# Layer-norm tail reordered across TensorE, ScalarE and VectorE: mean sums split from square sums, second-half statistics moved earlier, scaling and shift steps re-interleaved

A Trainium2 kernel in raw Bass, reviewed for correctness before it was run.

## The reference

~~~python
import math
import jax, jax.numpy as jnp
from jax import lax
import numpy as np
D_MODEL = 1024
BATCH = 1
SEQ = 512
DEPTH = 2
N_META = 16
N_EVEN = (DEPTH + 1) // 2
N_ODD = DEPTH // 2
S5_WIDTH = D_MODEL // 2
S5_GROUP = 16
S5_GROUPS = S5_WIDTH // S5_GROUP
S5_STATE = 64
S5_DT_MIN = 0.001
S5_DT_MAX = 0.1
SB_HEAD_DIM = 64
SB_WIDTH = D_MODEL // 2
SB_HEADS = SB_WIDTH // SB_HEAD_DIM
SB_BLOCK = 128
HG_WIDTH = D_MODEL
HG_DK = 128
HG_HEADS = HG_WIDTH // HG_DK
HG_DV = HG_WIDTH // HG_HEADS
HG_CHUNK = 64
D_FF = 4 * D_MODEL
IN_AB = S5_WIDTH + 3 * SB_WIDTH
IN_C = 4 * HG_WIDTH
ALPHA = (2.0 * DEPTH) ** 0.25
BETA = (8.0 * DEPTH) ** -0.25
LN_EPS = 1e-5
RMS_EPS = 1e-6
kernel_name = 'hybrid_s5_stickbreak_hgrn2_deepnorm_meta'
def layer_norm(x, g, b):
    xf = x.astype(jnp.float32)
    mu = jnp.mean(xf, axis=-1, keepdims=True)
    var = jnp.mean(jnp.square(xf - mu), axis=-1, keepdims=True)
    return (xf - mu) * lax.rsqrt(var + LN_EPS) * g + b
def s5_mixer(u, lam_re, lam_im, log_dt, b_re, b_im, c_re, c_im, d, w_glu, b_glu):
    bn, seq_len, _ = u.shape
    f32 = jnp.float32
    uf = u.astype(f32).reshape(bn, seq_len, S5_GROUPS, S5_GROUP)
    lam = lax.complex(lam_re.astype(f32), lam_im.astype(f32))
    dt = jnp.exp(log_dt.astype(f32))[:, None]
    lam_bar = jnp.exp(lam * dt)
    b_mat = lax.complex(b_re.astype(f32), b_im.astype(f32))
    b_bar = ((lam_bar - 1.0) / lam)[:, :, None] * b_mat
    bu = jnp.einsum('blgh,gph->blgp', uf.astype(jnp.complex64), b_bar)
    a = jnp.broadcast_to(lam_bar, (1, seq_len) + lam_bar.shape)
    def combine(left, right):
        a_l, s_l = left
        a_r, s_r = right
        return a_r * a_l, a_r * s_l + s_r
    _, states = lax.associative_scan(combine, (a, bu), axis=1)
    c_mat = lax.complex(c_re.astype(f32), c_im.astype(f32))
    y = jnp.real(jnp.einsum('blgp,ghp->blgh', states, c_mat)) + d.astype(f32) * uf
    y = jax.nn.gelu(y.reshape(bn, seq_len, S5_WIDTH))
    return y * jax.nn.sigmoid(y @ w_glu + b_glu)
def _stick_breaking_block(qb, kb, vb, start):
    z = jnp.einsum('bhqd,bhkd->bhqk', qb, kb)
    nq = qb.shape[2]
    nk = kb.shape[2]
    visible = jnp.arange(nk)[None, :] < (start + jnp.arange(nq))[:, None]
    log_keep = jnp.where(visible, jax.nn.log_sigmoid(-z), 0.0)
    later = lax.cumsum(log_keep, axis=3, reverse=True) - log_keep
    w = jnp.where(visible, jnp.exp(jax.nn.log_sigmoid(z) + later), 0.0)
    return jnp.einsum('bhqk,bhkd->bhqd', w, vb)
def stick_breaking_attention(q, k, v):
    bn, seq_len = q.shape[0], q.shape[1]
    f32 = jnp.float32
    q = q.astype(f32).transpose(0, 2, 1, 3) * (SB_HEAD_DIM ** -0.5)
    k = k.astype(f32).transpose(0, 2, 1, 3)
    v = v.astype(f32).transpose(0, 2, 1, 3)
    blocks = [(0, N_META)] + [(N_META + i * SB_BLOCK, SB_BLOCK)
                              for i in range((seq_len - N_META) // SB_BLOCK)]
    outs = [_stick_breaking_block(q[:, :, s:s + n], k[:, :, :s + n], v[:, :, :s + n], s)
            for s, n in blocks]
    o = jnp.concatenate(outs, axis=2)
    return o.transpose(0, 2, 1, 3).reshape(bn, seq_len, SB_HEADS * SB_HEAD_DIM)
def hgrn_lower_bound(gamma, layer):
    p = jax.nn.softmax(gamma.astype(jnp.float32), axis=0)
    return (jnp.cumsum(p, axis=0) - p[0])[layer]
def _to_chunks(t, n_chunks):
    bn, _, nh, dd = t.shape
    return t.reshape(bn, n_chunks, HG_CHUNK, nh, dd).transpose(1, 0, 3, 2, 4)
def hgrn2_mixer(q, f_pre, i_in, g, lb, norm_g):
    bn, seq_len, _ = q.shape
    f32 = jnp.float32
    f = lb + (1.0 - lb) * jax.nn.sigmoid(f_pre.astype(f32))
    log_f = jnp.log(f)
    k = 1.0 - f
    pad = HG_CHUNK - N_META
    n_chunks = (seq_len + pad) // HG_CHUNK
    def heads(t, dd):
        t = t.astype(f32).reshape(bn, seq_len, HG_HEADS, dd)
        return _to_chunks(jnp.pad(t, ((0, 0), (pad, 0), (0, 0), (0, 0))), n_chunks)
    qh, kh, vh, lh = heads(q, HG_DK), heads(k, HG_DK), heads(i_in, HG_DV), heads(log_f, HG_DK)
    causal = jnp.tril(jnp.ones((HG_CHUNK, HG_CHUNK), dtype=bool))
    def step(state, xs):
        qc, kc, vc, lc = xs
        b = jnp.cumsum(lc, axis=2)
        b_last = b[:, :, -1:, :]
        q_dec = qc * jnp.exp(b)
        scores = jnp.einsum('bhtd,bhsd->bhts', q_dec, kc * jnp.exp(-b))
        scores = jnp.where(causal, scores, 0.0)
        o = (jnp.einsum('bhts,bhse->bhte', scores, vc)
             + jnp.einsum('bhtd,bhde->bhte', q_dec, state))
        state = (jnp.exp(b_last[:, :, 0, :])[..., None] * state
                 + jnp.einsum('bhsd,bhse->bhde', kc * jnp.exp(b_last - b), vc))
        return state, o
    s0 = jnp.zeros((bn, HG_HEADS, HG_DK, HG_DV), f32)
    _, o = lax.scan(step, s0, (qh, kh, vh, lh))
    o = o.transpose(1, 0, 3, 2, 4).reshape(bn, seq_len + pad, HG_HEADS, HG_DV)[:, pad:]
    o = o * lax.rsqrt(jnp.mean(jnp.square(o), axis=-1, keepdims=True) + RMS_EPS)
    o = o * norm_g.astype(f32).reshape(HG_HEADS, HG_DV)
    return o.reshape(bn, seq_len, HG_WIDTH) * jax.nn.silu(g.astype(f32))
def setup_inputs(seed: int = 0) -> dict:
    key = jax.random.key(seed)
    ks = jax.random.split(key, 32)
    f32 = jnp.float32
    nrm = lambda k, shape, scale: jax.random.normal(k, shape, f32) * scale
    n_arange = jnp.pi * jnp.arange(S5_STATE, dtype=f32)
    return {
        'x': nrm(ks[0], (BATCH, SEQ, D_MODEL), 1.0),
        'meta': nrm(ks[1], (N_META, D_MODEL), 1.0),
        'w_in_ab': nrm(ks[2], (N_EVEN, D_MODEL, IN_AB), D_MODEL ** -0.5),
        's5_lam_re': -0.5 * jnp.exp(nrm(ks[3], (N_EVEN, S5_GROUPS, S5_STATE), 0.05)),
        's5_lam_im': n_arange + nrm(ks[4], (N_EVEN, S5_GROUPS, S5_STATE), 0.01),
        's5_log_dt': jax.random.uniform(ks[5], (N_EVEN, S5_GROUPS), f32,
                                        minval=math.log(S5_DT_MIN), maxval=math.log(S5_DT_MAX)),
        's5_b_re': nrm(ks[6], (N_EVEN, S5_GROUPS, S5_STATE, S5_GROUP), (2.0 * S5_GROUP) ** -0.5),
        's5_b_im': nrm(ks[7], (N_EVEN, S5_GROUPS, S5_STATE, S5_GROUP), (2.0 * S5_GROUP) ** -0.5),
        's5_c_re': nrm(ks[8], (N_EVEN, S5_GROUPS, S5_GROUP, S5_STATE), S5_STATE ** -0.5),
        's5_c_im': nrm(ks[9], (N_EVEN, S5_GROUPS, S5_GROUP, S5_STATE), S5_STATE ** -0.5),
        's5_d': nrm(ks[10], (N_EVEN, S5_GROUPS, S5_GROUP), 1.0),
        's5_w_glu': nrm(ks[11], (N_EVEN, S5_WIDTH, S5_WIDTH), S5_WIDTH ** -0.5),
        's5_b_glu': nrm(ks[12], (N_EVEN, S5_WIDTH), 0.01),
        'w_out_ab': nrm(ks[13], (N_EVEN, S5_WIDTH + SB_WIDTH, D_MODEL), BETA * (S5_WIDTH + SB_WIDTH) ** -0.5),
        'w_in_c': nrm(ks[14], (N_ODD, D_MODEL, IN_C), D_MODEL ** -0.5),
        'hgrn_gamma': nrm(ks[15], (DEPTH, HG_WIDTH), 0.1),
        'hgrn_norm_g': 1.0 + nrm(ks[16], (N_ODD, HG_WIDTH), 0.01),
        'w_out_c': nrm(ks[17], (N_ODD, HG_WIDTH, D_MODEL), BETA * HG_WIDTH ** -0.5),
        'ln_mix_g': 1.0 + nrm(ks[18], (DEPTH, D_MODEL), 0.01),
        'ln_mix_b': nrm(ks[19], (DEPTH, D_MODEL), 0.01),
        'mlp_w_up': nrm(ks[20], (DEPTH, D_MODEL, D_FF), D_MODEL ** -0.5),
        'mlp_b_up': nrm(ks[21], (DEPTH, D_FF), 0.01),
        'mlp_w_down': nrm(ks[22], (DEPTH, D_FF, D_MODEL), BETA * D_FF ** -0.5),
        'mlp_b_down': nrm(ks[23], (DEPTH, D_MODEL), 0.01),
        'ln_mlp_g': 1.0 + nrm(ks[24], (DEPTH, D_MODEL), 0.01),
        'ln_mlp_b': nrm(ks[25], (DEPTH, D_MODEL), 0.01),
    }
def reference(x, meta, w_in_ab, s5_lam_re, s5_lam_im, s5_log_dt, s5_b_re, s5_b_im, s5_c_re, s5_c_im,
              s5_d, s5_w_glu, s5_b_glu, w_out_ab, w_in_c, hgrn_gamma, hgrn_norm_g, w_out_c,
              ln_mix_g, ln_mix_b, mlp_w_up, mlp_b_up, mlp_w_down, mlp_b_down, ln_mlp_g, ln_mlp_b):
    bn = x.shape[0]
    h = jnp.concatenate([jnp.broadcast_to(meta.astype(x.dtype)[None], (bn, N_META, D_MODEL)), x], axis=1)
    seq_len = h.shape[1]
    for layer in range(DEPTH):
        if layer % 2 == 0:
            e = layer // 2
            proj = h @ w_in_ab[e]
            u = proj[..., :S5_WIDTH]
            qkv = proj[..., S5_WIDTH:].reshape(bn, seq_len, 3, SB_HEADS, SB_HEAD_DIM)
            a_out = s5_mixer(u, s5_lam_re[e], s5_lam_im[e], s5_log_dt[e], s5_b_re[e], s5_b_im[e],
                             s5_c_re[e], s5_c_im[e], s5_d[e], s5_w_glu[e], s5_b_glu[e])
            b_out = stick_breaking_attention(qkv[:, :, 0], qkv[:, :, 1], qkv[:, :, 2])
            mix = jnp.concatenate([a_out, b_out], axis=-1) @ w_out_ab[e]
        else:
            o_idx = layer // 2
            proj = h @ w_in_c[o_idx]
            q, f_pre, i_in, g = jnp.split(proj, 4, axis=-1)
            lb = hgrn_lower_bound(hgrn_gamma, layer)
            mix = hgrn2_mixer(q, f_pre, i_in, g, lb, hgrn_norm_g[o_idx]) @ w_out_c[o_idx]
        h = layer_norm(ALPHA * h + mix, ln_mix_g[layer], ln_mix_b[layer])
        hid = jnp.square(jax.nn.relu(h @ mlp_w_up[layer] + mlp_b_up[layer]))
        h = layer_norm(ALPHA * h + hid @ mlp_w_down[layer] + mlp_b_down[layer],
                       ln_mlp_g[layer], ln_mlp_b[layer])
    return h[:, N_META:, :]
_drawn_inputs = setup_inputs
def setup_inputs(seed=0):
    import zlib
    import numpy as np
    out = dict(_drawn_inputs(seed))
    spreads = {}
    factors = {'meta': 3.853,
     's5_lam_re': 64.0,
     's5_lam_im': 49.28,
     's5_log_dt': 51.136,
     's5_b_re': 64.0,
     's5_b_im': 64.0,
     's5_c_re': 64.0,
     's5_c_im': 64.0,
     's5_b_glu': 59.334,
     'hgrn_gamma': 3.03,
     'hgrn_norm_g': 46.612,
     'ln_mix_g': 3.787,
     'ln_mix_b': 3.706,
     'mlp_b_up': 7.979,
     'mlp_b_down': 22.504,
     'ln_mlp_g': 3.774,
     'ln_mlp_b': 3.601}
    for name, (base, spread) in spreads.items():
        noise = np.random.default_rng([zlib.crc32(name.encode()), seed]).standard_normal(out[name].shape)
        drawn = base * np.exp(spread * noise) if base else spread * noise
        out[name] = __import__('jax').numpy.asarray(drawn.astype(out[name].dtype))
    for name, factor in factors.items():
        out[name] = (out[name] * factor).astype(out[name].dtype)
    return out
~~~

## The kernel before

This version passed the check below.

Parts that the change does not touch are left out, as marked.

~~~python
from contextlib import ExitStack
import concourse.bass as bass
from concourse import mybir
ALU = mybir.AluOpType
ACT = mybir.ActivationFunctionType
F32 = mybir.dt.float32
F32R = mybir.dt.float32r
I32 = mybir.dt.int32
P = 128
D = 1024
KC = D // P
SEQ, NMETA = 512, 16
L = SEQ + NMETA
LH = L // 2
LPAD = 640
LEAD = 112
ALPHA = 4.0 ** 0.25
LN_EPS = 1e-5
RMS_EPS = 1e-6
SLOT = 2048
CH = 4
NCH = L // CH
NBLK = 5
NPAIR = 4
HGC = 9
GATE_MAX = 43.0
MAGIC = 12582912.0
TWO_PI = (6.28125, 0.0019350051879882812, 3.0199159819e-07)
INV_TWO_PI = 0.15915494309189535
RING = 3
STAGES = {}
# ... lines 32 to 44 left out
NSLOTS = _plan()
TOK = {"q0", "q1", "q2", "q3", "g", "out_c", "up10", "down10", "up11", "down11"}
IN_TMP = ["glu", "up00", "down00", "up01", "up10", "down10", "up11"]
LN_STAGE = ["out_ab", "down01", "out_c", "down11"]
IN_HALVES = {("up10", 0), ("up10", 1)}
# ... lines 50 to 59 left out
EMPTIED = _emptied()
FREE = 1
NROWS = 13
BIG = 1.0e30
UNIT_A = 432
UNIT = (UNIT_A, 400, 512)
NUNIT = 6 * NPAIR
class Chain:
    def __init__(self, eng, sem):
        self.eng, self.sem, self.count = eng, sem, 0
    def step(self, ins):
        ins.then_inc(self.sem, 1)
        self.count += 1
    def settle(self):
        self.eng.wait_ge(self.sem, self.count)
def trunk(nc, x, meta, w_in_ab, s5_lam_re, s5_lam_im, s5_log_dt, s5_b_re, s5_b_im, s5_c_re, s5_c_im,
          s5_d, s5_w_glu, s5_b_glu, w_out_ab, w_in_c, hgrn_gamma, hgrn_norm_g, w_out_c,
          ln_mix_g, ln_mix_b, mlp_w_up, mlp_b_up, mlp_w_down, mlp_b_down, ln_mlp_g, ln_mlp_b, out):
    with ExitStack() as ctx:
        def sb(name, shape, dt=F32, where=ctx):
            return where.enter_context(nc.sbuf_tensor(name, shape, dt))
        def sem(name):
            return ctx.enter_context(nc.semaphore(name))
# ... lines 83 to 185 left out
        pb = ctx.enter_context(nc.psum_tensor("pb", [P, 8, 512], F32))
# ... lines 187 to 195 left out
        def width(name):
            return (L - start(name)) // 2
        def part(name, ap, a):
            z_ = start(name) + a * width(name)
            return ap[:, z_:z_ + width(name)]
# ... lines 201 to 206 left out
        def flat(name, ap):
            return ap[:, NMETA:L] if name in TOK else ap
        def ln_bank(name, b):
            return pb[:, b:b + 2, 0:width(name)]
        def ln_part(name, b, a):
            return pb[:, b + a, 0:width(name)]
        rows_in = sem("rows_in")
# ... lines 214 to 328 left out
        def squares(m):
            return sqs[:, :] if m == 0 else tmq[:, m % 2, :]
        def gain_shift(n, m):
            layer, which = divmod(n, 2)
            g, b = 32 * which + 8 * layer + m, 32 * which + 16 + 8 * layer + m
# ... lines 334 to 390 left out
        def _(pool):
# ... lines 392 to 400 left out
            def lows_ln(n):
# ... lines 402 to 418 left out
                if n < 3:
                    for a in range(2):
                        for m in range(KC):
                            pool.wait_ge(ln_out, 16 * n + 8 * a + m + 1)
                            pool.wait_ge(ln_hi, 16 * n + 8 * a + m + 1)
                            pool.tensor_tensor(part(name, hl[:, m, :], a), part(name, h[:, m, :], a),
                                               part(name, hh[:, m, :].bitcast(F32), a), ALU.subtract).then_inc(ready, 1)
            pool.memset(ident[:, :], 0.0).then_inc(consts, 1)
            pool.wait_ge(consts, 1)
# ... lines 428 to 455 left out
            for i in range(NPAIR):
# ... lines 457 to 467 left out
                pool.wait_ge(ge_step, i * 5 + 4)
                pool.tensor_copy(in_chunks(hh[:, i, :]), by_token(y)).then_inc(ge_step, 1)
                pool.wait_ge(ge_step, i * 5 + 5)
                pool.tensor_tensor(in_chunks(hl[:, i, :]), by_token(y), in_chunks(hh[:, i, :].bitcast(F32)),
                                   ALU.subtract).then_inc(y_ready, 1)
            lows("glu")
# ... lines 474 to 498 left out
        def _(pe):
            def arrived(c):
                pe.wait_ge(w_lo, c + 1)
            def products(name, t, c, w0, rh, rl, first, last, hi=True, lo=True):
                lh, ll = wh[:, c % RING, w0:w0 + P], wl[:, c % RING, w0:w0 + P]
                bank = 2 * ((STAGES[name][2] + t) % 2)
                todo = [(lh, rh)] if hi else []
                todo += [(lh, rl)] if lo else []
                todo += [(ll, rh)] if hi else []
                for k, (lhs, rhs) in enumerate(todo):
                    for b, a, z_ in spans(name):
                        mm = pe.matmul(pb[:, bank + b, 0:z_ - a], lhs, rhs[:, a:z_], start=first and hi and k == 0,
                                       stop=last and k == len(todo) - 1)
                return mm
            def products_half(name, t, c, w0, rh, rl, a, first, last, hi=True, lo=True):
                lh, ll = wh[:, c % RING, w0:w0 + P], wl[:, c % RING, w0:w0 + P]
                o = pb[:, 2 * ((STAGES[name][2] + t) % 2) + a, 0:width(name)]
                todo = [(lh, rh)] if hi else []
                todo += [(lh, rl)] if lo else []
                todo += [(ll, rh)] if hi else []
                for k, (lhs, rhs) in enumerate(todo):
                    mm = pe.matmul(o, lhs, part(name, rhs, a), start=first and hi and k == 0, stop=last and k == len(todo) - 1)
                return mm
            def run(name, rh, rl, ready_=None, order=None, cols_=256, kcs=KC, first=0, between=None, norm=None):
# ... lines 523 to 533 left out
                        for n, kc in enumerate(order or range(kcs)):
                            if j == 0 and k == 0 and ready_:
                                pe.wait_ge(*ready_(n))
                            mm = products(name, t, s0 + j, kc * cols_ + k * P, rh[:, kc, :], rl[:, kc, :], n == 0, n == kcs - 1)
                            if between and n < kcs - 1:
                                between(t, n)
                            if norm is not None and t == 4 and n == kcs // 2:
                                guess_mean(name, norm)
                        mm.then_inc(tile_done, 1)
                        if between:
                            between(t, kcs - 1)
            def ones_half(name, b, a, w, src, first, last):
                return pe.matmul(pb[:, b + a, 0:width(name)], w[:, :], part(name, src, a), start=first, stop=last)
            def guess_mean(name, n):
                pe.wait_ge(summed, n + 1)
                for a in range(2):
                    mm = ones_half(name, 4, a, half_w, total, True, True)
                mm.then_inc(ln_mean, 1)
            def first_sums(name, n, a):
                pe.wait_ge(d_summed, n + 1)
                ones_half(name, 6, a, mean_w, total, True, False)
                pe.wait_ge(sq_added, 6 * n + 6)
                pe.wait_ge(centred, 13 * n + 11)
                ones_half(name, 4, a, mean_w, sqs, True, False)
            def last_sum(name, n, a):
                pe.wait_ge(centred, 13 * n + 12 + a)
                ones_half(name, 6, a, mean_w, h[:, 7, :], False, True).then_inc(ln_s1, 1)
            def last_square(name, n, a):
                pe.wait_ge(squared, 9 * n + 8 + a)
                ones_half(name, 4, a, mean_w, tmq[:, 1, :], False, True).then_inc(ln_s2, 1)
            def last_tile(name, n, rh, rl, c, w0, order):
                kcs = len(order)
                for a in range(2):
                    for i, kc in enumerate(order):
                        mm = products_half(name, KC - 1, c, w0(kc), rh[:, kc, :], rl[:, kc, :], a, i == 0, i == kcs - 1)
                        if i == kcs - 1:
                            mm.then_inc(tile_done if a else half_done, 1)
                        if a and i == 0:
                            first_sums(name, n, 0)
                        if a and i == 2:
                            last_sum(name, n, 0)
                        if a and i == 4:
                            last_square(name, n, 0)
                first_sums(name, n, 1)
            def run_after(name, n):
                s0, _, t0, _ = STAGES[name]
                ln = LN_STAGE[n]
                arrived(s0)
                pe.wait_ge(*free_bank(name, 0))
                pe.wait_ge(centred, 13 * n + 12)
                for a in range(2):
                    if a:
                        pe.wait_ge(*free_bank(name, 1))
                    for kc in range(KC + 1):
                        if kc < KC:
                            pe.wait_ge(ln_hi, 16 * n + 8 * a + kc + 1)
                            for k in range(2):
                                products_half(name, k, s0, kc * 256 + k * P, hh[:, kc, :], hl[:, kc, :], a, kc == 0, False,
                                              lo=False)
                        if kc >= 1:
                            pe.wait_ge(ready, 8 + 16 * n + 8 * a + kc)
                            for k in range(2):
                                mm = products_half(name, k, s0, (kc - 1) * 256 + k * P, hh[:, kc - 1, :], hl[:, kc - 1, :], a,
                                                   False, kc == KC, hi=False)
                                if a and kc == KC:
                                    mm.then_inc(tile_done, 1)
                        if a == 0 and kc == 2:
                            last_sum(ln, n, 1)
                        if a == 0 and kc == 4:
                            last_square(ln, n, 1)
                run(name, hh, hl, first=1)
            def run_tok(name, starts, pieces=None):
                s0, slots, t0, _ = STAGES[name]
                per = len(starts)
                for j in range(slots):
                    c = s0 + j
                    arrived(c)
                    for k, (a, rows) in enumerate(starts):
                        pe.wait_ge(*free_bank(name, j * per + k))
                        o = pb[0:rows, 2 * ((t0 + j * per + k) % 2), 0:256]
                        for kc in range(KC):
                            w = slice(kc * 256, (kc + 1) * 256)
                            pe.matmul(o, hh[:, kc, a:a + rows], wh[:, c % RING, w], start=kc == 0, stop=False)
                            pe.matmul(o, hh[:, kc, a:a + rows], wl[:, c % RING, w], start=False, stop=False)
                            mm = pe.matmul(o, hl[:, kc, a:a + rows], wh[:, c % RING, w], start=False, stop=kc == KC - 1)
                        mm.then_inc(tile_done, 1)
                        if pieces:
                            pieces(k)
            def mlp(layer, n):
                for half in range(2):
                    if half == 0:
                        run_after(f"up{layer}0", n)
                    else:
                        run(f"up{layer}1", hh, hl)
                    seen = 16 * (2 * layer + half)
                    run(f"down{layer}{half}", hidh, hidl, lambda k: (hid_ready, seen + k + 1), cols_=P, kcs=16,
# ... lines 630 to 647 left out
            pe.wait_ge(xt_res, 16)
            run("uqk", hh, hl, lambda n: (ready, n + 1))
            pe.wait_ge(bc_in, 16 * 6)
            for ri in range(2):
# ... lines 652 to 857 left out
            def mean_squares(i):
                pe.wait_ge(o_out, i * 2 + 2)
                pe.matmul(pb[:, 4, :], rms_w[:, :], sqs[:, 16:L], start=True, stop=True).then_inc(ms_done, 1)
            def pair(p):
                a, b = 2 * p - 2, 2 * p - 1
# ... lines 863 to 877 left out
                else:
                    if p == 1:
                        pe.wait_ge(consts, 5)
                    keys(a)
                    run(f"f{p}", hh, hl, between=in_f)
                run(f"q{p}", hh, hl, between=in_q)
                run_tok(f"i{p}", [(0, NMETA)] + [(NMETA + t * P, P) for t in range(4)], in_i)
            def in_g(t, n):
# ... lines 886 to 896 left out
            keys(6)
            run("g", hh, hl, between=in_g)
            s0 = STAGES["out_c"][0]
            arrived(s0)
# ... lines 901 to 904 left out
                for k in range(2):
                    mm = products("out_c", k, s0, kc * 256 + k * P, mh[:, kc, :], ml[:, kc, :], kc == 0, kc == KC - 1)
                    if kc == KC - 1:
                        mm.then_inc(tile_done, 1)
            run("out_c", mh, ml, first=1, norm=2)
            mlp(1, 2)
            def turn(kc, t):
                return pe.transpose(pb[:, out_bank(t, kc // 4), (kc % 4) * P:(kc % 4 + 1) * P],
                                    h[:, kc, NMETA + t * P:NMETA + (t + 1) * P], ident[:, :])
            for a in range(2):
                for kc in range(KC):
                    pe.wait_ge(ln_out, 48 + 8 * a + kc + 1)
                    if a and kc == 4:
                        pe.wait_ge(ot_copied_act, 2)
                    for t in (2 * a, 2 * a + 1):
                        mm = turn(kc, t)
                        if kc % 4 == 3:
                            mm.then_inc(ot_done, 1)
                    if a == 0 and kc == 2:
                        last_sum("down11", 3, 1)
                    if a == 0 and kc == 4:
                        last_square("down11", 3, 1)
        @block.scalar
        def _(act):
            me = Chain(act, act_self)
            exp_ln = "natural_log_exp_and_others"
            act.preload_act_table_set(exp_ln)
            def high(c):
                if c < NSLOTS:
                    act.wait_ge(w_in[c % RING], 16 * (c // RING + 1))
                    act.activation(wh[:, c % RING, :], raw[:, c % RING, :], ACT.Copy).then_inc(w_hi, 1)
            def run(name, empty):
                s0, slots, t0, tiles = STAGES[name]
                per = tiles // slots
                for t in range(tiles):
                    act.wait_ge(tile_done, t0 + t + 1)
                    empty(t, dense(name, t), (t0 + t) % 2).then_inc(emptied_by["act"], 1)
                    if (t + 1) % per == 0:
                        high(s0 + t // per + 2)
            for k, src in enumerate([ln_mix_g, ln_mix_b, ln_mlp_g, ln_mlp_b]):
# ... lines 945 to 958 left out
            for kc in range(KC):
                act.wait_ge(xt_res, 2 * (kc + 1))
                act.activation(hh[:, kc, :], h[:, kc, :], ACT.Copy).then_inc(xt_hi, 1)
                if kc == 3:
                    high(0)
# ... lines 964 to 1053 left out
            def outputs(i):
                act.wait_ge(pv_done, 6 * i + 6)
                act.activation(hh[:, i + 4, 16:L], pb[:, 7 - i % 2, :], ACT.Copy).then_inc(o_hi, 1)
            def gelu_gate(i):
                act.wait_ge(ge_in, i + 1)
                me.step(act.activation(ge[:, :], ga[:, :], ACT.Exp, scale=-2.0 * 0.7978845608028654))
                me.settle()
                me.step(act.activation(ge[:, :], ge[:, :], ACT.Ln, bias=1.0))
                me.settle()
                act.activation(ge[:, :], ge[:, :], ACT.Exp, scale=-1.0).then_inc(ge_gate, 1)
            def softplus_0():
                act.wait_ge(z0_ready, 2)
                softplus_part(w0[:, :, :], pb[:, 6, 0:P].rearrange("p (a b) -> p a b", a=2)).then_inc(l0_ready, 1)
            for g in range(NUNIT):
# ... lines 1068 to 1076 left out
                if g == 7:
                    act.wait_ge(pv0_done, 1)
                    act.activation(hh[:, 4:8, 0:NMETA], pb[:, 6, 256:256 + 4 * NMETA].rearrange("p (a b) -> p a b", a=4),
                                   ACT.Copy).then_inc(o_hi, 1)
                if i and n == 2:
# ... lines 1082 to 1086 left out
            outputs(NPAIR - 1)
            def into_tmp(name, func, bias=None):
                first = tmp_before(name)
                def into(t, ap):
                    return hcols(name, ap) if (name, t) in IN_HALVES else cols(name, ap)
                def empty(t, o, par):
                    act.wait_ge(tmp_free, first + t + 1)
                    if bias is None:
                        return act.activation(into(t, tmp[:, par, :]), o, func)
                    return act.activation(into(t, tmp[:, par, :]), o, func, bias=bias(t))
                return empty
            s0, _, t0, per = STAGES["glu"]
            for m in range(per):
                e = tmp[:, (t0 + m) % 2, :]
                act.wait_ge(*emptied("glu", m))
                me.step(act.activation(e, e, ACT.Exp, scale=-1.0))
                me.settle()
                me.step(act.activation(e, e, ACT.Ln, bias=1.0))
                me.settle()
                act.activation(e, e, ACT.Exp, scale=-1.0).then_inc(gate_ready, 1)
            high(s0 + 2)
            for m in range(4):
                act.wait_ge(glu_out, m + 1)
                act.activation(in_chunks(hh[:, m, :]), by_token(uqk[:, m, :]), ACT.Copy).then_inc(mix_hi, 1)
            def guess_inv_sqrt(x_, o, ready_, n):
                act.wait_ge(ready_, n)
                me.step(act.activation(o, x_, ACT.Ln))
                me.settle()
                act.activation(o, o, ACT.Exp, scale=-0.5).then_inc(guessed, 1)
            def run_ln(n):
                name = LN_STAGE[n]
                s0, slots, t0, tiles = STAGES[name]
                per = tiles // slots
                def square(m):
                    act.wait_ge(centred, 13 * n + (m + 1 if m < 4 else m + 5))
                    if m >= 2:
                        act.wait_ge(sq_added, 6 * n + m - 2)
                    act.activation(flat(name, squares(m)), flat(name, h[:, m, :]), ACT.Square).then_inc(squared, 1)
                def last_square(a):
                    act.wait_ge(centred, 13 * n + 12 + a)
                    act.wait_ge(sq_added, 6 * n + 5)
                    act.activation(part(name, tmq[:, 1, :], a), part(name, h[:, 7, :], a), ACT.Square).then_inc(squared, 1)
                def square_of_mean(a):
                    act.wait_ge(ln_s1, 2 * n + 1 + a)
                    act.activation(part(name, sqs[:, :], a), ln_part(name, 6, a), ACT.Square).then_inc(s1_squared, 1)
                def guess(a):
                    guess_inv_sqrt(part(name, total[:, :], a), part(name, tmq[:, 0, :], a), var_out, 2 * n + 1 + a)
                for t in range(KC - 1):
                    if t == 4:
                        for m in range(4):
                            square(m)
                    if t >= 4:
                        square(t)
                    if (t + 1) % per == 0:
                        high(s0 + t // per + 2)
                high(s0 + slots + 1)
                last_square(0)
                square_of_mean(0)
                guess(0)
                for a in range(2):
                    for m in range(KC):
                        if a == 0 and m == 6:
                            guess(1)
                        act.wait_ge(scaled, 16 * n + 8 * a + m + 1)
                        _, b = gain_shift(n, m)
                        hm = part(name, h[:, m, :], a)
                        if n < 3:
                            act.activation(part(name, hh[:, m, :], a), hm, ACT.Identity, bias=b).then_inc(ln_hi, 1)
                        act.activation(hm, hm, ACT.Identity, bias=b).then_inc(ln_out, 1)
                        if a == 0 and m == 2:
                            last_square(1)
                        if a == 0 and m == 3:
                            square_of_mean(1)
                        if n == 3 and a and 1 <= m < 5:
                            copy_out((m - 1) % 2, (m - 1) // 2)
                if n == 3:
                    for g in range(2):
                        copy_out(2, g)
            def copy_out(t, g):
                act.wait_ge(ot_done, {(0, 0): 1, (1, 0): 2, (0, 1): 3, (1, 1): 4, (2, 0): 5, (2, 1): 7}[t, g])
                act.activation(o_tok[:, t, 512 * g:512 * (g + 1)], pb[:, out_bank(t, g), :], ACT.Copy).then_inc(ot_copied_act, 1)
            run_ln(0)
            def mlp(layer):
                for half in range(2):
                    c0 = 64 + 32 * layer + 16 * half
                    run(f"up{layer}{half}", into_tmp(f"up{layer}{half}", ACT.Relu, lambda t: cols_a[:, c0 + t:c0 + t + 1]))
                    if half == 0:
                        run(f"down{layer}0", into_tmp(f"down{layer}0", ACT.Identity,
                                                      lambda t: cols_b[:, 32 + 8 * layer + t:32 + 8 * layer + t + 1]))
                run_ln(2 * layer + 1)
            mlp(0)
            def f_gate(n):
                e = tmp[:, n % 2, :]
                act.wait_ge(*emptied(f"f{n // 2}", n % 2))
                me.step(act.activation(e, e, ACT.Exp, scale=-1.0))
                me.settle()
                me.step(act.activation(e, e, ACT.Ln, bias=1.0))
                me.settle()
                me.step(act.activation(e, e, ACT.Exp, scale=-1.0))
                me.settle()
                act.activation(lf[:, :], e, ACT.Ln, bias=lbp[:, 5, n:n + 1],
                               scale=lbp[:, 6, n:n + 1]).then_inc(f_ln, 1)
            def f_decay(n):
# ... lines 1190 to 1197 left out
            def take_o(i):
                act.wait_ge(o_done, i + 1)
                act.wait_ge(normed, i)
                act.activation(sqs[:, 16:L], pb[:, 5, :], ACT.Square).then_inc(o_out, 1)
                act.activation(total[:, 16:L], pb[:, 5, :], ACT.Copy).then_inc(o_out, 1)
            def guess(i):
                guess_inv_sqrt(sg[:, 16:L], rg[:, 16:L], ms_out, i + 1)
# ... lines 1205 to 1272 left out
        def _(dve):
            me = Chain(dve, dve_self)
            TT, TS, STT = dve.tensor_tensor, dve.tensor_scalar, dve.scalar_tensor_tensor
# ... lines 1276 to 1280 left out
            for kc in range(KC + 1):
# ... lines 1282 to 1291 left out
                if kc >= 1:
                    dve.wait_ge(xt_res, 2 * kc)
                    dve.wait_ge(xt_hi, kc)
                    TT(hl[:, kc - 1, :], h[:, kc - 1, :], hh[:, kc - 1, :].bitcast(F32), ALU.subtract).then_inc(ready, 1)
            dve.wait_ge(rows_t, 1)
            me.step(dve.tensor_copy(cols_a[:, :], pb[:, 4, 0:P]))
# ... lines 1298 to 1346 left out
            PR, PI = (lambda k: pw[:, 0, :, k]), (lambda k: pw[:, 1, :, k])
# ... lines 1348 to 1377 left out
            def powers_times(o, k1, srcr, srci, neg, done):
# ... lines 1379 to 1386 left out
                if neg:
                    line1 = o[:, 1].rearrange("p a b c -> p (a b c)")
                    STT(line1, line1, -1.0, t.rearrange("p a b c -> p (a b c)"), ALU.mult, ALU.subtract).then_inc(done, 1)
                else:
                    TT(o[:, 1], o[:, 1], t, ALU.add).then_inc(done, 1)
# ... lines 1392 to 1431 left out
            def outputs(q):
                dve.wait_ge(y_done, q + 1)
                y = halves(uqk[:, q, :])
                STT(y, y, cols_b[:, 52 + q:53 + q], pb[:, 6:8, 0:LH], ALU.mult, ALU.add).then_inc(s5_y, 1)
            xr, xi = pb[:, 0:4, 0:NCH], pb[:, 0:4, NCH:2 * NCH]
            va, vb, vc, vd = (vq[:, k] for k in range(4))
# ... lines 1438 to 1462 left out
            def soft(g):
# ... lines 1464 to 1466 left out
                if g >= 6:
                    dve.wait_ge(acc_ready, g - 3)
                STT(sp[:, n, 0:c], pb[:, n, 0:c], 0.0, al[:, g % 2, 0:c], ALU.max, ALU.add).then_inc(sp_ready, 1)
            def later_a(g, hd):
                a, o = sp[:, hd, :], lb[:, hd, :]
                dve.wait_ge(sp_ready, g + 1)
                me.step(TT(o, a[:, 288:432], a[:, 16:160], ALU.add))
                me.settle()
                TT(o[:, P:144], o[:, P:144], a[:, 0:16], ALU.add).then_inc(later_ready, 1)
            def later_b(g, i, hd):
# ... lines 1477 to 1481 left out
            def outputs_low(i):
                dve.wait_ge(o_hi, i + 2)
                TT(hl[:, i + 4, 16:L], pb[:, 7 - i % 2, :], hh[:, i + 4, 16:L].bitcast(F32),
                   ALU.subtract).then_inc(o_evac, 1)
            def soft_0():
                dve.wait_ge(l0_ready, 1)
                STT(sp0[:, :, :], pb[:, 6, 0:P].rearrange("p (a b) -> p a b", a=2), 0.0, w0[:, :, :], ALU.max,
                    ALU.add).then_inc(sp0_ready, 1)
            for g in range(NUNIT):
# ... lines 1491 to 1501 left out
                if g == 7:
                    dve.wait_ge(o_hi, 1)
                    TT(hl[:, 4:8, 0:NMETA], pb[:, 6, 256:256 + 4 * NMETA].rearrange("p (a b) -> p a b", a=4),
                       hh[:, 4:8, 0:NMETA].bitcast(F32), ALU.subtract).then_inc(o_evac, 1)
                if i and n == 3:
                    outputs_low(i - 1)
# ... lines 1508 to 1520 left out
            for m in range(4):
                dve.wait_ge(mix_hi, m + 1)
                TT(in_chunks(hl[:, m, :]), by_token(uqk[:, m, :]), in_chunks(hh[:, m, :].bitcast(F32)),
                   ALU.subtract).then_inc(mix_ready, 1)
            def residual(name):
                _, _, t0, tiles = STAGES[name]
                for t in range(tiles):
                    hm = flat(name, h[:, t, :])
                    wait_tile(name, t)
                    STT(hm, hm, ALPHA, flat(name, tmp[:, (t0 + t) % 2, :]), ALU.mult, ALU.add).then_inc(tmp_free, 1)
            def inv_sqrt(guess, x_, t, o, n):
                dve.wait_ge(guessed, n)
                step(TT(t, guess, guess, ALU.mult))
                step(STT(t, t, -0.5, x_, ALU.mult, ALU.mult))
                step(STT(o, t, 1.5, guess, ALU.add, ALU.mult))
            def layer_norm(n, scale):
                name = LN_STAGE[n]
                t0 = STAGES[name][2]
                tot, tops = hcols(name, total[:, :]), ln_bank(name, 6)
                def hm(m):
                    return hcols(name, h[:, m, :])
                for t in range(4):
                    hc = cols(name, h[:, t, :])
                    dve.wait_ge(tile_done, t0 + t + 1)
                    me.step(STT(hc, hc, scale, dense(name, t), ALU.mult, ALU.add))
                    me.settle()
                    dve.sem_inc(emptied_by["dve"], 1)
                    if t == 1:
                        step(TT(tops, hm(0), hm(1), ALU.add))
                    if t == 2:
                        step(TT(tops, tops, hm(2), ALU.add))
                    if t == 3:
                        TT(tot, tops, hm(3), ALU.add).then_inc(summed, 1)
                dve.wait_ge(ln_mean, n + 1)
                for m in range(4):
                    TT(hm(m), hm(m), ln_bank(name, 4), ALU.subtract).then_inc(centred, 1)
                for m in range(4, KC):
                    STT(hm(m), hm(m), scale, ln_bank(name, 4), ALU.mult, ALU.subtract).then_inc(centred, 1)
                dve.wait_ge(centred, 13 * n + 8)
                step(TT(tops, hm(0), hm(1), ALU.add))
                step(TT(tops, tops, hm(2), ALU.add))
                step(TT(tops, tops, hm(3), ALU.add))
                for t in range(4, KC - 1):
                    hc = cols(name, h[:, t, :])
                    dve.wait_ge(tile_done, t0 + t + 1)
                    TT(hc, hc, dense(name, t), ALU.add).then_inc(centred, 1)
                    dve.wait_ge(centred, 13 * n + t + 5)
                    dve.sem_inc(emptied_by["dve"], 1)
                    if t < KC - 2:
                        step(TT(tops, tops, hm(t), ALU.add))
                    else:
                        TT(tot, tops, hm(t), ALU.add).then_inc(d_summed, 1)
                def last_add(a):
                    dve.wait_ge(tile_done if a else half_done, t0 + KC if a else n + 1)
                    h7 = part(name, h[:, 7, :], a)
                    TT(h7, h7, pb[:, 2 + a, 0:width(name)], ALU.add).then_inc(centred, 1)
                    if a:
                        dve.wait_ge(centred, 13 * n + 13)
                        dve.sem_inc(emptied_by["dve"], 1)
                def variance(a):
                    dve.wait_ge(s1_squared, 2 * n + 1 + a)
                    dve.wait_ge(ln_s2, 2 * n + 1 + a)
                    STT(part(name, total[:, :], a), ln_part(name, 4, a), LN_EPS, part(name, sqs[:, :], a), ALU.add,
                        ALU.subtract).then_inc(var_out, 1)
                def settle_mean(m, a):
                    hp = part(name, h[:, m, :], a)
                    me.step(TT(hp, hp, ln_part(name, 6, a), ALU.subtract))
                last_add(0)
                variance(0)
                for a in range(2):
                    for m in range(3):
                        settle_mean(m, a)
                    inv_sqrt(part(name, tmq[:, 0, :], a), part(name, total[:, :], a), part(name, tmq[:, 1, :], a),
                             ln_part(name, 4, a), 2 * n + 1 + a + (8 if n >= 2 else 0))
                    for m in range(KC):
                        if m + 2 > 2 and m + 2 < KC:
                            settle_mean(m + 2, a)
                        me.settle()
                        g, _ = gain_shift(n, m)
                        hp = part(name, h[:, m, :], a)
                        STT(hp, hp, g, ln_part(name, 4, a), ALU.mult, ALU.mult).then_inc(scaled, 1)
                        if a == 0 and m == 2:
                            last_add(1)
                        if a == 0 and m == 5:
                            variance(1)
            def hidden(name):
                t0 = STAGES[name][2]
                freed = 2 + tmp_before(name)
                for t in range(16):
                    par = (t0 + t) % 2
                    a, r = flat(name, tmq[:, par, :]), flat(name, tmp[:, par, :])
                    wait_tile(name, t)
                    me.step(TT(a, r, r, ALU.mult))
                    TT(flat(name, hidh[:, t, :]), r, r, ALU.mult).then_inc(tmp_free, 1)
                    me.settle()
                    dve.wait_ge(tmp_free, freed + t + 1)
                    TT(flat(name, hidl[:, t, :]), a, flat(name, hidh[:, t, :].bitcast(F32)), ALU.subtract).then_inc(hid_ready, 1)
            def mlp(layer):
                hidden(f"up{layer}0")
                residual(f"down{layer}0")
                hidden(f"up{layer}1")
                layer_norm(2 * layer + 1, 1.0)
            layer_norm(0, ALPHA)
# ... lines 1624 to 1628 left out
            me.step(dve.memset(same[:, :], 1.0))
            me.settle()
            step(dve.memset(keep[:, 0:1], 0.0))
            step(dve.memset(keep[:, 16:L].rearrange("p (c j) -> p c j", j=64)[:, :, 0:1], 0.0))
# ... lines 1633 to 1641 left out
            def f_keys(n):
                dve.wait_ge(f_exp, n * 2 + 2)
                me.settle()
                TT(kd[:, n, :], tmp[:, n % 2, :], tmq[:, n % 2, :], ALU.mult).then_inc(f_kd, 1)
                step(dve.tensor_copy(elast[:, n, :], qd[:, n, 15:L:64]))
# ... lines 1647 to 1663 left out
            def states(i):
                dve.wait_ge(kv_done, i + 1)
                dve.tensor_copy(st[:, 0, :], pb[:, 4, 0:P]).then_inc(states_ready, 1)
                for c in range(1, 8):
                    k = (c - 1) // 2
                    dve.wait_ge(states_ready, 8 * i + c)
                    STT(st[:, c, :], st[:, c - 1, :], elast[:, i, c:c + 1], pb[:, 6 + (c + 1) % 2, k * P:(k + 1) * P],
                        ALU.mult, ALU.add).then_inc(states_ready, 1)
            def take_ms(i):
                dve.wait_ge(ms_done, i + 1)
                TS(sg[:, 16:L], pb[:, 4, :], RMS_EPS, None, ALU.add).then_inc(ms_out, 1)
            def finish(i):
                dve.wait_ge(ms_out, i + 1)
                inv_sqrt(rg[:, 16:L], sg[:, 16:L], on[:, i, 16:L], sg[:, 16:L], i + 5)
                dve.wait_ge(o_out, 2 * i + 2)
                TT(on[:, i, 16:L], sg[:, 16:L], total[:, 16:L], ALU.mult).then_inc(normed, 1)
            def g_clamp(n):
                dve.wait_ge(*emptied("g", n))
                TS(tmq[:, n % 2, 16:L], tmp[:, n % 2, 16:L], -GATE_MAX, None, ALU.max).then_inc(g_clamped, 1)
            def gate(n):
# ... lines 1684 to 1688 left out
                if n >= 2:
                    dve.wait_ge(mix_ready, 4 + n - 1)
                STT((bc, lf)[n % 2][:, 16:L], on[:, n, 16:L], cols_b[:, 72 + n:73 + n], e, ALU.mult, ALU.mult).then_inc(ho, 1)
            for p in range(NPAIR):
                a, b = 2 * p - 2, 2 * p - 1
# ... lines 1694 to 1737 left out
_INS = ['x', 'meta', 'w_in_ab', 's5_lam_re', 's5_lam_im', 's5_log_dt', 's5_b_re', 's5_b_im', 's5_c_re', 's5_c_im',
        's5_d', 's5_w_glu', 's5_b_glu', 'w_out_ab', 'w_in_c', 'hgrn_gamma', 'hgrn_norm_g', 'w_out_c',
        'ln_mix_g', 'ln_mix_b', 'mlp_w_up', 'mlp_b_up', 'mlp_w_down', 'mlp_b_down', 'ln_mlp_g', 'ln_mlp_b']
def kernel(**inputs):
# ... lines 1742 to 1747 left out
    for name in _INS:
        a = _np.ascontiguousarray(inputs[name])
        arrays[f"in_{name}"] = a
        args.append(nc.dram_tensor(f"in_{name}", a.shape, _mybir.dt.from_np(a.dtype), kind="ExternalInput").ap())
    args.append(nc.dram_tensor("out_h", (1, SEQ, D), F32, kind="ExternalOutput").ap())
# ... lines 1753 to 1756 left out
~~~

## The change

The change shortens the serial tail of each of the four layer norms. TensorE now finishes a half's mean before its sum of squares, so VectorE can begin subtracting the mean while the squares are still being reduced. The second half's statistics are issued at the end of the last tile instead of inside the next stage. VectorE derives the sum of the four centred chunks from the earlier total and the guessed mean, and ScalarE writes `hh` one chunk ahead of the in-place shift so that the next matmuls start sooner.

~~~diff
--- before.py
+++ after.py
@@ -548,11 +548,12 @@
                 pe.wait_ge(summed, n + 1)
                 for a in range(2):
                     mm = ones_half(name, 4, a, half_w, total, True, True)
                 mm.then_inc(ln_mean, 1)
-            def first_sums(name, n, a):
+            def first_sum(name, n, a):
                 pe.wait_ge(d_summed, n + 1)
                 ones_half(name, 6, a, mean_w, total, True, False)
+            def first_squares(name, n, a):
                 pe.wait_ge(sq_added, 6 * n + 6)
                 pe.wait_ge(centred, 13 * n + 11)
                 ones_half(name, 4, a, mean_w, sqs, True, False)
             def last_sum(name, n, a):
@@ -568,17 +569,21 @@
                         mm = products_half(name, KC - 1, c, w0(kc), rh[:, kc, :], rl[:, kc, :], a, i == 0, i == kcs - 1)
                         if i == kcs - 1:
                             mm.then_inc(tile_done if a else half_done, 1)
                         if a and i == 0:
-                            first_sums(name, n, 0)
+                            first_sum(name, n, 0)
+                        if a and i == 1:
+                            last_sum(name, n, 0)
                         if a and i == 2:
-                            last_sum(name, n, 0)
-                        if a and i == 4:
+                            first_squares(name, n, 0)
+                        if a and i == 3:
                             last_square(name, n, 0)
-                first_sums(name, n, 1)
+                first_sum(name, n, 1)
+                first_squares(name, n, 1)
+                last_sum(name, n, 1)
+                last_square(name, n, 1)
             def run_after(name, n):
                 s0, _, t0, _ = STAGES[name]
-                ln = LN_STAGE[n]
                 arrived(s0)
                 pe.wait_ge(*free_bank(name, 0))
                 pe.wait_ge(centred, 13 * n + 12)
                 for a in range(2):
@@ -596,12 +601,8 @@
                                 mm = products_half(name, k, s0, (kc - 1) * 256 + k * P, hh[:, kc - 1, :], hl[:, kc - 1, :], a,
                                                    False, kc == KC, hi=False)
                                 if a and kc == KC:
                                     mm.then_inc(tile_done, 1)
-                        if a == 0 and kc == 2:
-                            last_sum(ln, n, 1)
-                        if a == 0 and kc == 4:
-                            last_square(ln, n, 1)
                 run(name, hh, hl, first=1)
             def run_tok(name, starts, pieces=None):
                 s0, slots, t0, _ = STAGES[name]
                 per = len(starts)
@@ -919,12 +920,8 @@
                     for t in (2 * a, 2 * a + 1):
                         mm = turn(kc, t)
                         if kc % 4 == 3:
                             mm.then_inc(ot_done, 1)
-                    if a == 0 and kc == 2:
-                        last_sum("down11", 3, 1)
-                    if a == 0 and kc == 4:
-                        last_square("down11", 3, 1)
         @block.scalar
         def _(act):
             me = Chain(act, act_self)
             exp_ln = "natural_log_exp_and_others"
@@ -1127,9 +1124,9 @@
                     act.wait_ge(sq_added, 6 * n + 5)
                     act.activation(part(name, tmq[:, 1, :], a), part(name, h[:, 7, :], a), ACT.Square).then_inc(squared, 1)
                 def square_of_mean(a):
                     act.wait_ge(ln_s1, 2 * n + 1 + a)
-                    act.activation(part(name, sqs[:, :], a), ln_part(name, 6, a), ACT.Square).then_inc(s1_squared, 1)
+                    act.activation(part(name, total[:, :], a), ln_part(name, 6, a), ACT.Square).then_inc(s1_squared, 1)
                 def guess(a):
                     guess_inv_sqrt(part(name, total[:, :], a), part(name, tmq[:, 0, :], a), var_out, 2 * n + 1 + a)
                 for t in range(KC - 1):
                     if t == 4:
@@ -1139,25 +1136,35 @@
                         square(t)
                     if (t + 1) % per == 0:
                         high(s0 + t // per + 2)
                 high(s0 + slots + 1)
+                def hi(m, a):
+                    act.wait_ge(scaled, 16 * n + 8 * a + m + 1)
+                    _, b = gain_shift(n, m)
+                    act.activation(part(name, hh[:, m, :], a), part(name, h[:, m, :], a), ACT.Identity,
+                                   bias=b).then_inc(ln_hi, 1)
+                def shifted(m, a):
+                    act.wait_ge(scaled, 16 * n + 8 * a + m + 1)
+                    _, b = gain_shift(n, m)
+                    hm = part(name, h[:, m, :], a)
+                    act.activation(hm, hm, ACT.Identity, bias=b).then_inc(ln_out, 1)
                 last_square(0)
                 square_of_mean(0)
                 guess(0)
+                last_square(1)
+                square_of_mean(1)
                 for a in range(2):
                     for m in range(KC):
-                        if a == 0 and m == 6:
+                        if n < 3:
+                            hi(m, a)
+                        else:
+                            shifted(m, a)
+                        if n < 3 and m >= 1:
+                            shifted(m - 1, a)
+                        if n < 3 and m == KC - 1:
+                            shifted(m, a)
+                        if a == 0 and m == 3:
                             guess(1)
-                        act.wait_ge(scaled, 16 * n + 8 * a + m + 1)
-                        _, b = gain_shift(n, m)
-                        hm = part(name, h[:, m, :], a)
-                        if n < 3:
-                            act.activation(part(name, hh[:, m, :], a), hm, ACT.Identity, bias=b).then_inc(ln_hi, 1)
-                        act.activation(hm, hm, ACT.Identity, bias=b).then_inc(ln_out, 1)
-                        if a == 0 and m == 2:
-                            last_square(1)
-                        if a == 0 and m == 3:
-                            square_of_mean(1)
                         if n == 3 and a and 1 <= m < 5:
                             copy_out((m - 1) % 2, (m - 1) // 2)
                 if n == 3:
                     for g in range(2):
@@ -1556,21 +1563,21 @@
                     TT(hm(m), hm(m), ln_bank(name, 4), ALU.subtract).then_inc(centred, 1)
                 for m in range(4, KC):
                     STT(hm(m), hm(m), scale, ln_bank(name, 4), ALU.mult, ALU.subtract).then_inc(centred, 1)
                 dve.wait_ge(centred, 13 * n + 8)
-                step(TT(tops, hm(0), hm(1), ALU.add))
-                step(TT(tops, tops, hm(2), ALU.add))
-                step(TT(tops, tops, hm(3), ALU.add))
-                for t in range(4, KC - 1):
+                def add(t):
                     hc = cols(name, h[:, t, :])
                     dve.wait_ge(tile_done, t0 + t + 1)
                     TT(hc, hc, dense(name, t), ALU.add).then_inc(centred, 1)
                     dve.wait_ge(centred, 13 * n + t + 5)
                     dve.sem_inc(emptied_by["dve"], 1)
-                    if t < KC - 2:
-                        step(TT(tops, tops, hm(t), ALU.add))
-                    else:
-                        TT(tot, tops, hm(t), ALU.add).then_inc(d_summed, 1)
+                add(4)
+                step(STT(tops, ln_bank(name, 4), -4.0, tot, ALU.mult, ALU.add))
+                step(TT(tops, tops, hm(4), ALU.add))
+                add(5)
+                step(TT(tops, tops, hm(5), ALU.add))
+                add(6)
+                TT(tot, tops, hm(6), ALU.add).then_inc(d_summed, 1)
                 def last_add(a):
                     dve.wait_ge(tile_done if a else half_done, t0 + KC if a else n + 1)
                     h7 = part(name, h[:, 7, :], a)
                     TT(h7, h7, pb[:, 2 + a, 0:width(name)], ALU.add).then_inc(centred, 1)
@@ -1579,31 +1586,46 @@
                         dve.sem_inc(emptied_by["dve"], 1)
                 def variance(a):
                     dve.wait_ge(s1_squared, 2 * n + 1 + a)
                     dve.wait_ge(ln_s2, 2 * n + 1 + a)
-                    STT(part(name, total[:, :], a), ln_part(name, 4, a), LN_EPS, part(name, sqs[:, :], a), ALU.add,
+                    STT(part(name, total[:, :], a), ln_part(name, 4, a), LN_EPS, part(name, total[:, :], a), ALU.add,
                         ALU.subtract).then_inc(var_out, 1)
                 def settle_mean(m, a):
                     hp = part(name, h[:, m, :], a)
                     me.step(TT(hp, hp, ln_part(name, 6, a), ALU.subtract))
-                last_add(0)
-                variance(0)
-                for a in range(2):
-                    for m in range(3):
-                        settle_mean(m, a)
+                def root(a):
                     inv_sqrt(part(name, tmq[:, 0, :], a), part(name, total[:, :], a), part(name, tmq[:, 1, :], a),
                              ln_part(name, 4, a), 2 * n + 1 + a + (8 if n >= 2 else 0))
-                    for m in range(KC):
-                        if m + 2 > 2 and m + 2 < KC:
-                            settle_mean(m + 2, a)
-                        me.settle()
-                        g, _ = gain_shift(n, m)
-                        hp = part(name, h[:, m, :], a)
-                        STT(hp, hp, g, ln_part(name, 4, a), ALU.mult, ALU.mult).then_inc(scaled, 1)
-                        if a == 0 and m == 2:
-                            last_add(1)
-                        if a == 0 and m == 5:
-                            variance(1)
+                def scale_(m, a):
+                    me.settle()
+                    g, _ = gain_shift(n, m)
+                    hp = part(name, h[:, m, :], a)
+                    STT(hp, hp, g, ln_part(name, 4, a), ALU.mult, ALU.mult).then_inc(scaled, 1)
+                last_add(0)
+                dve.wait_ge(ln_s1, 2 * n + 1)
+                for m in range(3):
+                    settle_mean(m, 0)
+                variance(0)
+                for m in range(3, 6):
+                    settle_mean(m, 0)
+                last_add(1)
+                root(0)
+                for m in range(KC):
+                    scale_(m, 0)
+                    if m == 0:
+                        settle_mean(6, 0)
+                        settle_mean(7, 0)
+                    if m == 1:
+                        variance(1)
+                    if m >= 2:
+                        settle_mean(m - 2, 1)
+                    if m == 6:
+                        root(1)
+                for m in range(KC):
+                    scale_(m, 1)
+                    if m == 0:
+                        settle_mean(6, 1)
+                        settle_mean(7, 1)
             def hidden(name):
                 t0 = STAGES[name][2]
                 freed = 2 + tmp_before(name)
                 for t in range(16):
~~~

## The check

The check is the build for the chip, then a run in the instruction-level simulator with its race detector on. The run must end, and the outputs must be finite and agree with the reference within bounds. The ways it can end:

A. it passes
B. a data race: two accesses to the same memory (SBUF, PSUM or DRAM) that nothing orders, a PSUM bank conflict among them
C. a semaphore race: a wait that different increments can meet, or an increment or clear that is not ordered with a wait and can change what the wait sees
D. deadlock or hang: instructions wait on each other for ever, whether the build finds the cycle, the simulator stops, or the run times out
E. NaN or inf turns up in an output or on the way
F. wrong values: finite, but they differ from the reference by more than the check allows
G. a read of memory that was never written or still holds another tile's data, or an access out of bounds
H. the build refuses the kernel: no space, an operand or instruction that the hardware rules do not allow, or a check of the builder such as low-precision accumulation
I. the chip stops the program with an error

## The review, before the run

**Semaphore counts.** Per norm, `centred` still rises by 13: eight centrings, `add(4)` to `add(6)` giving 9 to 11, then 12 and 13 from `last_add`. `squared` rises by 9, `ln_s1`, `ln_s2`, `s1_squared` and `var_out` by 2, and `scaled` and `ln_out` by 16. `ln_hi` rises by 16 for `n < 3`. `hi` and `shifted` each run in ascending `m`, so the Pool and TensorE thresholds still name the right chunk.

**Deadlock.** TensorE's new `last_square(name, n, 1)` needs ScalarE's `last_square(1)`. That sits behind `guess(0)`, then `variance(0)`, then `s1_squared` and the first `ln_s2`, all of which TensorE has already allowed. `last_add(1)` needs only the final `tile_done`. `variance(1)` at `m == 1` precedes `guess(1)`, which needs `scaled` at 16n+4, and `root(1)` comes at `m == 6`. No cycle.

**`total` and `sqs`.** `square_of_mean(a)` now overwrites half `a` of `total`. It waits for `ln_s1`, and TensorE's read in `first_sum(a)` comes earlier in its in-order stream. The in-place `variance` is elementwise. `sqs` is not rewritten until long after `ln_s2`. Safe.

**Banks 4 to 7.** The new STT reads bank pair 4 and 5 before `d_summed`. `first_squares` follows `first_sum`, which waits for `d_summed`. It has one PSUM input. Safe.

**Numerics.** The sum of four centred chunks is `tot - 4*guess`, which `STT(tops, ln_bank(name, 4), -4.0, tot, ...)` computes. Correct.

**`tmq`.** Slot 0 is rewritten by `guess`, after Pool's adds through `sq_added`, `ln_s2` and `var_out`. Slot 1 is rewritten by `root`, after `ln_s2`. Safe.

**`h`, first half, chunks 0 to 2: least trusted.** The old order was `last_add(0)`, `variance(0)`, then `settle_mean`. `variance(0)` waits for `s1_squared`, which ScalarE raises after every `square(m)`. The old `ln_s1` also came after `pe.wait_ge(sq_added, 6 * n + 6)`.

Both protections are gone for three writes. VectorE now does `dve.wait_ge(ln_s1, 2 * n + 1)` and then `settle_mean(0..2, 0)`, rewriting `h[:, m, :]` in place. TensorE reaches that `ln_s1` through `first_sum`, which waits for `d_summed`, and `last_sum`, which waits for `centred` at 13n+12. Both are VectorE's own increments. The `sq_added` wait now stands after it, in `first_squares`.

ScalarE reads the same columns in `square(0..2)`, waiting for `centred`. The question is whether anything carries its completion to VectorE.

- Weights are one candidate. For the `down` stages there is one tile per slot, so `high(s0+7)` follows `square(5)` and TensorE's last tile needs that slot. Norms 1 and 3 are ordered by accident.
- For `out_ab` and `out_c` there are two tiles per slot. `high(s0+3)` is issued at `t == 3`, before the squares at `t == 4`. The last tile uses slot `s0+3`, so nothing is ordered unless Pool's omitted lines put its square additions before that slot's low part.
- `free_bank` for these tiles follows VectorE's own `emptied_by["dve"]`.

In norm 0, then, VectorE's write and ScalarE's read of `h` have no visible happens-before path, even though the squares will usually finish first in time. Chunks 3 to 5 follow `variance(0)` and are ordered.

**Bank 6.** The same early start lets VectorE read `ln_part(name, 6, 0)` while ScalarE's `square_of_mean(0)` reads it. Both are released by the same `ln_s1` value. The Trainium skill's PSUM page says that two engines on one bank and quadrant collide even when both only read. Formerly `s1_squared` separated them. Second-half reads of bank 7 follow `variance(1)` and are ordered.

**Output transposes.** `ln_out` now implies that both `last_add` reads of banks 2 and 3 are done, and `scaled` for half 1 follows all half-0 reads. Safe as far as the visible lines show.

Chances: A 0.20, B 0.71, C 0.02, D 0.02, E 0.01, F 0.02, G 0.01, H 0.01, I 0.00.

Forecast: B

## The result

The version failed with a data race.

~~~text
RaceCondition: Single-core race (core 0)
WRITE(h) without proper synchronization with prior op READ(h) which is Activation instruction #231, but this WRITE is only synchronized with Activation instructions through #230.
Prior Instruction I-10559 : ACT Activation wait:S[centred]>=1 out=[dt.float32@sqs_set:[[528, 128], [1, 528]]] in=[dt.float32@h_set:[[4224, 128], [1, 528]], 0, 1, 0] func=ActivationFunctionType.Square  update:S[squared]++1
Current Instruction I-12372 : DVE TensorTensor wait:S[ln_s1]>=1 out=[dt.float32@h_set:[[4224, 128], [1, 264]]] in=[dt.float32@h_set:[[4224, 128], [1, 264]], dt.float32@pb_set+3072:[[4096, 128], [1, 264]]] op=AluOpType.subtract  update:S[dve_self]++1
~~~

## The repair

A later version passed the same check. Against the failing version:

~~~diff
--- before.py
+++ after.py
@@ -1595,23 +1595,24 @@
                 def root(a):
                     inv_sqrt(part(name, tmq[:, 0, :], a), part(name, total[:, :], a), part(name, tmq[:, 1, :], a),
                              ln_part(name, 4, a), 2 * n + 1 + a + (8 if n >= 2 else 0))
                 def scale_(m, a):
                     me.settle()
                     g, _ = gain_shift(n, m)
                     hp = part(name, h[:, m, :], a)
                     STT(hp, hp, g, ln_part(name, 4, a), ALU.mult, ALU.mult).then_inc(scaled, 1)
                 last_add(0)
-                dve.wait_ge(ln_s1, 2 * n + 1)
-                for m in range(3):
+                dve.wait_ge(squared, 9 * n + 7)
+                dve.wait_ge(s1_squared, 2 * n + 1)
+                for m in range(2):
                     settle_mean(m, 0)
                 variance(0)
-                for m in range(3, 6):
+                for m in range(2, 6):
                     settle_mean(m, 0)
                 last_add(1)
                 root(0)
                 for m in range(KC):
                     scale_(m, 0)
                     if m == 0:
                         settle_mean(6, 0)
                         settle_mean(7, 0)
                     if m == 1:
~~~

## Why

The fault lies in moving three in-place writes of `h` ahead of the wait that used to protect them. In the failing version VectorE runs this after `last_add(0)`:

`dve.wait_ge(ln_s1, 2 * n + 1)`
`for m in range(3):` / `settle_mean(m, 0)`

and only then `variance(0)`. In the earlier version `variance(0)` came first, and its `dve.wait_ge(s1_squared, 2 * n + 1 + a)` stood before every `settle_mean`. ScalarE raises `s1_squared` in `square_of_mean`, which it issues after all its `square(m)` calls.

The message names both accesses.
- **The write** waits for `S[ln_s1]>=1`, so `2 * n + 1` is 1 and n is 0. It covers 264 columns from offset 0 of `h`, which is chunk 0, half 0. Its second input is at `pb` offset 3072, which is 6 × 512, bank 6. This is `settle_mean(0, 0)` of norm 0.
- **The read** waits for `S[centred]>=1` and writes `sqs`. In `square(m)` the threshold is `13 * n + m + 1` for `m < 4`, and `squares(m)` is `sqs` only for `m == 0`. This is `square(0)` of norm 0, reading all 528 columns.

In the lines shown, VectorE can learn at this point that norm 0's squares are done only through TensorE's increments, the last of which is `ln_s1`.
- On TensorE, `first_sum` waits for `d_summed` and `last_sum` waits for `centred`. Both are VectorE's own increments.
- The `sq_added` wait, which would have carried news of the squares, moved into `first_squares`. For half 0 that is now issued after `last_sum`.
- What remains in the lines shown is the weight slot, `arrived(c)`.

In `run_ln` the activation just before `square(0)` is the `high(...)` at `t == 3`. That fits the message: the read is #231 and the write is ordered only through #230. It also fits two tiles per slot in `out_ab`, where the last tile uses slot `s0 + 3`, the one filled at `t == 3`. The `STAGES` lines are left out, so this is a match and not a proof.

If the write came first, the square would be taken of a chunk whose residual mean had already been removed. The identity "mean of squares minus square of mean" would then use two different sets of values.

The repair replaces the `ln_s1` wait with two others.
- `dve.wait_ge(squared, 9 * n + 7)`: each norm adds nine to `squared`, seven from `square(0)` to `square(6)` and then two from `last_square`. The value 9n+7 therefore means that all seven full-width reads of `h` are complete. This orders the reported pair and the reads of chunks 1 to 6.
- `dve.wait_ge(s1_squared, 2 * n + 1)`: ScalarE raises this after its own wait for `ln_s1`, so it replaces the removed wait and VectorE still sees a finished mean. It also puts ScalarE's read of bank 6 in `square_of_mean(0)` before `settle_mean` reads that bank on VectorE. In the failing version one `ln_s1` value released both.

These waits cure the fault, because each names the completion of the conflicting access. Changing `range(3)` to `range(2)` and `range(3, 6)` to `range(2, 6)` only moves chunk 2 behind `variance(0)`. With the two waits in place it plays no part in the ordering.

Some points stay open. Since `square_of_mean` follows the squares in ScalarE's queue, the `s1_squared` wait alone may have satisfied the checker (not run). The `squared` wait alone would leave the shared read of bank 6 unordered and would no longer say that the mean is ready (not run). The message reports one race, so no run shows whether it would also have reported bank 6, or the same hole in norm 2.

## On a chip

By the message, nothing orders ScalarE's square against VectorE's rewrite of `h` in norm 0, so a late square would give a wrong variance, though the squares are issued much earlier and would usually finish first. The shared read of bank 6 is the nearer danger: the Trainium skill's PSUM page says that two engines reading one bank and quadrant at once raise a collision error and mostly get wrong data. Neither was run on a chip.

## The review in hindsight

The review named the letter, the pair of engines, the buffer and the norm. The deciding step was to trace `ln_s1` backwards. It found that `first_sum` and `last_sum` wait only on VectorE's own `d_summed` and `centred`, and that "The `sq_added` wait now stands after it, in `first_squares`."

It then tested whether another path could carry the news. It followed the weight slots and found that `high(s0+3)` is issued at `t == 3`, before the squares at `t == 4`. The message fits this, since the write was ordered through #230 and the square was #231. It kept the left-out Pool lines open as the one way the order might still hold.

It also pointed to the shared read of bank 6. No run reported that, but the repair's `s1_squared` wait orders it.

## What to carry to other kernels

When a consumer is moved ahead of a wait, list every access that the wait ordered, including reads by other engines of a buffer that the consumer rewrites in place. Trace the replacement semaphore back to its sources: if all of them are the waiting engine's own increments, it says nothing new about a third engine. Splitting a producer step can lose an ordering in the same way, because a wait that stood before the increment may end up after it. Check PSUM reads by different engines against each other too, since the skill's PSUM page counts simultaneous reads of one bank and quadrant as collisions.
